# A change to a kernel

A Trainium2 kernel in raw Bass. Each change is traced through the code before it is run; then its result is given, and at the end why.

## The inputs

From the reference program:

~~~python
D_MODEL = 1024
BATCH = 1
SEQ = 256
DEPTH = 1
N_DIFF_HEADS = 4
DIFF_HEAD_DIM = 64
DIFF_V_DIM = 2 * DIFF_HEAD_DIM
DIFF_WIDTH = N_DIFF_HEADS * DIFF_V_DIM
N_MLSTM_HEADS = 4
MLSTM_QK_DIM = 64
MLSTM_V_DIM = 128
MLSTM_WIDTH = N_MLSTM_HEADS * MLSTM_V_DIM
MIX_WIDTH = DIFF_WIDTH + MLSTM_WIDTH
CONV_WIDTH = 4
CHUNK = 64
Q_BLOCK = 128
D_FF = 4 * D_MODEL
ROPE_THETA = 10000.0
EPS = 1e-6
IN_SIZES = (
    N_DIFF_HEADS * 2 * DIFF_HEAD_DIM,
    N_DIFF_HEADS * 2 * DIFF_HEAD_DIM,
    DIFF_WIDTH,
    N_MLSTM_HEADS * MLSTM_QK_DIM,
    N_MLSTM_HEADS * MLSTM_QK_DIM,
    MLSTM_WIDTH,
    MLSTM_WIDTH,
    N_MLSTM_HEADS,
    N_MLSTM_HEADS,
)
IN_WIDTH = sum(IN_SIZES)
IN_OFFSETS = tuple(int(o) for o in np.cumsum(IN_SIZES)[:-1])
CONV_CH = 2 * N_MLSTM_HEADS * MLSTM_QK_DIM
DEPTH_2 = 2
N_HEADS = 16
HEAD_DIM = D_MODEL // N_HEADS
ROPE_DIM = HEAD_DIM // 4
ROPE_THETA_2 = 500000.0
ATTN_SCALE = HEAD_DIM ** -0.5
N_DIL = len(DILATED_PAIRS)
BAND_BLOCK = 128
def setup_inputs(seed=0):
    out = dict(first_inputs(seed))
    for name, value in second_inputs(seed + 1).items():
        if name != "x":
            out[name + "_2"] = value
    return out
def setup_inputs(seed=0):
    import zlib
    import numpy as np
    out = dict(_drawn_inputs(seed))
    spreads = {}
    factors = {'conv_b': 5.146,
     'b_igate': 8.0,
     'lambda_q2': 5.863,
     'lambda_k2': 8.0,
     'a_q_norm_2': 5.524,
     'a_k_norm_2': 6.022,
     'b_q_norm_2': 7.272,
     'b_k_norm_2': 7.165,
     'ffn_conv_b_2': 8.0,
     'lambda_q1': 8.0,
     'lambda_k1': 8.0}
    for name, (base, spread) in spreads.items():
        noise = np.random.default_rng([zlib.crc32(name.encode()), seed]).standard_normal(out[name].shape)
        drawn = base * np.exp(spread * noise) if base else spread * noise
        out[name] = __import__('jax').numpy.asarray(drawn.astype(out[name].dtype))
    for name, factor in factors.items():
        out[name] = (out[name] * factor).astype(out[name].dtype)
    return out
~~~

## The kernel

This version passes the check below. Parts that the changes do not touch are left out, as marked.

~~~python
from contextlib import ExitStack, contextmanager
import numpy as np
import concourse.bass as bass
import concourse.mybir as mybir
F32 = mybir.dt.float32
F32R = mybir.dt.float32r
ALU = mybir.AluOpType
ACT = mybir.ActivationFunctionType
AX = mybir.AxisListType
P = 128
S = 256
TOK = S // P
D = 1024
KT = D // P
HD = 64
# ... lines 16 to 21 left out
VD = 128
# ... lines 23 to 27 left out
ROT = 16
# ... lines 29 to 45 left out
        for to in range(TOK):
# ... lines 47 to 50 left out
    for qt in range(TOK):
        tq = token_at[qt * P:(qt + 1) * P][:, None]
        own = token_at[qt * P:(qt + 1) * P][None, :]
        for g, ks in ((0, token_at[None, :]), (1, own), (2, own)):
# ... lines 55 to 91 left out
class Plan:
# ... lines 93 to 116 left out
    def at(self, s, key, k, i=0):
        per = s.per.get(key, 0) if s.trips > 1 else 0
        v = s.base.get(key, 0) + k
        return v if per == 0 else i * per + v
    def filled(self, s, name, i=0):
        bank, n = s.use[name]
        return self.at(s, ("bank", bank), n + 1, i)
    def free(self, s, name, i=0):
        bank, n = s.use[name]
        return self.at(s, ("bank", bank), n, i)
# ... lines 127 to 136 left out
def turn_stage(name, **more):
    return Stage(name, uses=[(f"h{j}", 4 + j) for j in range(4)], counts={"hiT": 8, **more})
def row_out_quarters():
    return [None] * 3 + ["r2"] + [None] * 3 + ["r3"]
def row_out_uses():
    return [("r0", 0), ("r2", 2), ("r1", 1), ("r3", 3)]
# ... lines 143 to 151 stand in the diff
        uses=[("dq0", 0), ("dq1", 1), ("gate_t", 7), ("dk0", 2), ("dk1", 3)]
        + [("mqk0", 4), ("mqk1", 5), ("mqk2", 6), ("mqk3", 7)]
        + [("dv0", 0), ("dv1", 1), ("gate_m", 4), ("qt0", 6), ("qt1", 7), ("mv0", 2), ("mv1", 3)]
        + [("kt0", 6), ("kt1", 7)],
        quarters=[None] * 3 + ["dq1"] + [None] * 3 + ["dk1"] + [None] * 3 + ["mqk3"]
        + [None] * 3 + ["dv1"] + [None] * 3 + ["mv1"],
        counts={"gates": 5, "lnf": 2, "gate_w": 2, "rot": 4, "cv": 4, "conv": 4, "ecv": 1, "mqk": 2, "dve_step": 12,
                "act_step": 2})
    uses = [("mo0", 4), ("mo1", 5)]
    for u in range(2 * NH1):
        uses += [(f"sA{u}", 0), (f"sB{u}", 1), (f"p{u}", 2), (f"o{u}", 3)]
    for h in range(NH1):
        uses += [(f"m{h}", 6), (f"ls{h}", 7)] + ([(f"lo{h - 1}", 6)] if h else [])
    mix = Stage("mix", uses=uses + [(f"lo{NH1 - 1}", 6)], quarters=[None] * 3 + ["mo1"],
                counts={"prob": 8, "pd": 8, "oms": 12, "wm": 4, "gated": 4, "orstd": 1, "osq": 3,
# ... lines 167 to 220 left out
def blocks_kernel(nc, ins, out, at_const, at_col, at_row):
    plan = make_plan()
    st = plan.stage
    at, filled, free = plan.at, plan.filled, plan.free
    with ExitStack() as ctx:
# ... lines 226 to 229 left out
        ps = ctx.enter_context(nc.psum_tensor("ps", [P, 8, 512], F32))
# ... lines 231 to 241 left out
        hid = sb("hid", [P, 4, S])
        qT = sb("qT", [P, 12, S])
        oT_hi = sb("oT_hi", [P, KT, S], F32R)
        oT_lo = sb("oT_lo", [P, KT, S], F32R)
        kT = sb("kT", [P, 12, S])
        vv = sb("vv", [P, TOK, 1536])
        sm = sb("sm", [P, 2, 512])
        prob = sb("prob", [P, 3, 512])
# ... lines 250 to 273 left out
        ident = const("ident")
        gm = xn[0:4, :, :].rearrange("p t (r s) -> p (t r) s", s=S)
        scaled = o_sb[:, 0, :].rearrange("p (f s) -> p f s", s=S)
        diag = o_sb[:, 1, 0:TOK * P].rearrange("p (t c) -> p t c", t=TOK)
        rbc = o_sb[:, 1, TOK * P:TOK * P + S]
        rope_r = o_sb[:, 1, 512:512 + 64 * TOK].rearrange("p (c t d) -> p c t d", c=2, t=TOK)
        pdf = qT[:, 8:11, :]
# ... lines 281 to 286 stand in the diff
                cell[name] = (sum(m for _, m in cell.values()), n)
            a, m = cell[name]
            return small[:, a:a + m]
        mqkT = kT[:, 4:8, :]
        turned_keys = prob
        lsm = hid[:].rearrange("p (a b) s -> p a (b s)", a=2)
        wmat = u32[:].rearrange("p (a s) -> p a s", a=2)
        def vm(tok):
            return vv[:, tok, 512:512 + 4 * 132].rearrange("p (h c) -> p h c", c=132)
        full = [sem(f"full{b}") for b in range(8)]
        drained = [sem(f"drained{b}") for b in range(8)]
        loaded = [sem(f"loaded{q}") for q in range(SLOTS)]
        hi_done = [sem(f"hi_done{q}") for q in range(SLOTS)]
        lo_done = [sem(f"lo_done{q}") for q in range(SLOTS)]
        used = [sem(f"used{q}") for q in range(SLOTS)]
        s = {n: sem(n) for n in (
# ... lines 303 to 309 stand in the diff
            return drained[stg.use[name][0]], filled(stg, name, i)
        def is_free(stg, name, i=0):
            return drained[stg.use[name][0]], free(stg, name, i)
        def bank(stg, name):
            return stg.use[name][0]
        def was_read(stg, n, i):
            by = stg.released[n]
            if isinstance(by, str):
                return is_full(stg, by, i)
# ... lines 319 to 321 left out
        def after_sum(name, rows_):
            return [[is_drained(st[name], f"{rows_}{2 * t + h}") for h in range(2)] for t in range(TOK)]
# ... lines 324 to 345 left out
        def _(sp):
# ... lines 347 to 360 left out
            def load_rows(stg, i, n0, nq, w, t0):
                for q in range(nq):
# ... lines 363 to 365 left out
                    r0 = (t0 + q) * P
# ... lines 367 to 419 left out
            for b, (t, h) in enumerate(((0, 0), (0, 1), (1, 0), (1, 1))):
                sp.wait_ge(*is_drained(st["ffn_b_tail"], f"acc{2 * t + h}"))
# ... lines 422 to 424 left out
        def units_a(hf):
            mask = const("mask_a", "p (t c) -> p t c", dict(t=TOK))
            for pr in range(4):
                for qt in range(TOK):
                    own = slice(qt * P, (qt + 1) * P)
                    yield dict(k=hf * 4 + pr, qt=qt, W=512, mask=mask[:, qt, :], residues=True,
                               scores=[(0, 256, pr, slice(0, S)), (256, 128, 4 + pr, own), (384, 128, 8 + pr, own)],
                               values=[(0, pr * P), (1, pr * P), (qt, 512 + pr * P), (qt, 1024 + pr * P)])
        def units_b(hf):
            mask = const("causal")
            for pr in range(4):
                for qt in range(TOK):
                    W = (qt + 1) * P
                    yield dict(k=hf * 4 + pr, qt=qt, W=W, mask=mask[:, 2 * P - W:2 * P], residues=False,
                               scores=[(0, W, pr, slice(0, W))], values=[(t, pr * P) for t in range(qt + 1)])
        def units_diff():
            for pr in range(NH1):
# ... lines 442 to 455 stand in the diff
            return 3 * g + 1
        @block.tensor
        def _(pe):
            def await_weights(stg, n, i):
                slot = plan.slot(stg, n)
# ... lines 461 to 466 left out
            def dense_rows(stg, i, n0, names, turned=None, tiles=range(KT), after=None, of=(aT_hi, aT_lo), ready=None):
                for k in tiles:
                    if ready:
                        pe.wait_ge(*ready[k])
                    q, kk = divmod(k, 2)
                    slot = await_weights(stg, n0 + q, i)
                    if turned and kk == 0:
                        pe.wait_ge(*is_drained(st[turned], f"h{q}"))
                    wh, wl = (w[:, slot, kk * 512:(kk + 1) * 512] for w in (w_hi, w_lo))
                    for t in range(TOK):
                        o = ps[:, bank(stg, names[t]), :]
                        if k == 0:
                            pe.wait_ge(*is_free(stg, names[t], i))
                        ah, al = (a[:, k, t * P:(t + 1) * P] for a in of)
                        pe.matmul(o, ah, wh, start=(k == 0), stop=False)
                        pe.matmul(o, ah, wl, start=False, stop=False)
                        last = pe.matmul(o, al, wh, start=False, stop=(k == KT - 1))
                        if k == KT - 1:
                            last.then_inc(full[bank(stg, names[t])], 1)
                    if kk == 1 and q < 3:
                        signal(stg, n0 + q, last)
                    if kk == 1 and after and q in after:
                        after[q]()
            def dense_cols(stg, i, n0, names, turned=None, after=None):
                for q in range(4):
                    slot = await_weights(stg, n0 + q, i)
                    if turned:
                        pe.wait_ge(*is_drained(st[turned], f"h{q}"))
                    for kk in range(2):
                        k = 2 * q + kk
                        for f in range(4):
# ... lines 498 to 500 left out
                            if k == 0:
                                pe.wait_ge(*is_free(stg, names[f], i))
# ... lines 503 to 505 left out
                            if k == KT - 1:
                                last.then_inc(full[bank(stg, names[f])], 1)
# ... lines 508 to 511 left out
            def last_rows(stg, n0, name, t, tiles=range(KT), of=(aT_hi, aT_lo)):
                b = bank(stg, name)
                o = ps[:, b, :]
                for k in tiles:
                    q, kk = divmod(k, 2)
                    slot = await_weights(stg, n0 + q, 0)
                    if k == 0:
                        pe.wait_ge(*is_free(stg, name))
# ... lines 520 to 524 left out
                    if k == KT - 1:
                        last.then_inc(full[b], 1)
                    elif t == TOK - 1 and kk == 1:
                        signal(stg, n0 + q, last)
            def last_down(stg, n0, tiles, t, h, release):
                for f in tiles:
# ... lines 531 to 538 left out
                    if end:
                        last.then_inc(full[2 * t + h], 1)
# ... lines 541 to 554 left out
            def turn(stg, src, order, t, ks):
                for k in ks:
                    b = bank(stg, f"h{k // 2}")
                    if t == 0 and k % 2 == 0:
                        pe.wait_ge(*is_free(stg, f"h{k // 2}"))
# ... lines 560 to 566 left out
                    if t == TOK - 1 and k % 2 == 1:
                        last.then_inc(full[b], 1)
            LOW, HIGH = range(KT // 2), range(KT // 2, KT)
            def turn_x(name, ready, t, ks, order=None):
                pe.wait_ge(*ready[t][ks[0] // (KT // 2)])
                turn(st[name], x, order, t, ks)
            def spread_scale(name):
                stg = st[name]
                pe.wait_ge(s["diag"], at(stg, "diag", 1))
                pe.wait_ge(*is_free(stg, "scale"))
# ... lines 577 to 579 left out
                last.then_inc(full[b], 1)
            def pick_scale(name):
                stg = st[name]
                pe.wait_ge(s["rstd"], at(stg, "rstd", 2))
                pe.wait_ge(*is_free(stg, "scale"))
                b = bank(stg, "scale")
# ... lines 586 to 590 left out
                last.then_inc(full[b], 1)
            def scores(stg, un, u):
                banks = [bank(stg, f"s{h}{u}") for h in "AB"]
                for h in "AB":
                    pe.wait_ge(*is_free(stg, f"s{h}{u}"))
                for j, (c, W, g, keys) in enumerate(un["scores"]):
                    for h in range(2):
                        r = slice(h * HD, (h + 1) * HD)
                        last = pe.matmul(ps[:, banks[h], c:c + W], qT[r, g, un["qt"] * P:(un["qt"] + 1) * P],
                                         kT[r, g, keys], start=True, stop=True)
                        if j == len(un["scores"]) - 1:
# ... lines 602 to 640 stand in the diff
                    b = bank(stg, names[h])
                    pe.wait_ge(*is_free(stg, names[h], i))
                    for j in range(2):
                        for t in range(TOK):
                            last = pe.transpose(ps[:, b, j * S + t * P:j * S + (t + 1) * P],
                                                src[:, t, (2 * h + j) * P:(2 * h + j + 1) * P], ident)
                    last.then_inc(full[b], 1)
            pe.wait_ge(s["ident_in"], 16)
            for ks in (LOW, HIGH):
                for t in range(TOK):
                    turn_x("norm_in1", in_ready, t, ks)
            S_ = st["in1"]
            dense_rows(S_, 0, 0, ("dq0", "dq1"), "norm_in1")
            pe.wait_ge(s["const_in"], 16)
            spread_scale("norm_in1")
            pe.wait_ge(s["gate_w"], at(S_, "gate_w", 2))
            pe.wait_ge(*is_free(S_, "gate_t"))
# ... lines 658 to 664 left out
            last.then_inc(full[7], 1)
# ... lines 666 to 669 left out
            pe.wait_ge(*is_free(S_, "gate_m"))
# ... lines 671 to 674 left out
            last.then_inc(full[4], 1)
# ... lines 676 to 682 left out
            for u in range(n + 3):
                if u == 0:
                    dense_rows(S_, 0, 0, ("mo0", "mo1"), tiles=MO_TILES[0])
                    for nm in ("qt0", "qt1", "kt0", "kt1", "dv0", "dv1"):
                        pe.wait_ge(*is_drained(st["in1"], nm))
                if u < n:
                    pr, qt, W = units[u]["head"], units[u]["tok"], units[u]["W"]
                    for c in range(2):
                        r = slice(c * HD, (c + 1) * HD)
                        pe.wait_ge(*is_free(S_, f"s{'AB'[c]}{u}"))
                        pe.matmul(ps[:, c, 0:W], qT[r, pr, qt * P:(qt + 1) * P], kT[r, pr, 0:W],
                                  start=True, stop=True).then_inc(full[c], 1)
                if u == 0:
                    pe.wait_ge(s["const_ready"], 1)
                    pe.wait_ge(s["mqk"], at(st["in1"], "mqk", 2))
                    for nm in ("mv0", "mv1"):
                        pe.wait_ge(*is_drained(st["in1"], nm))
                h, odd = divmod(u, 2)
                if h < NH1 and not odd:
                    pe.wait_ge(*is_free(S_, f"m{h}"))
                    pe.matmul(ps[:, 6, 0:S], sel[0:4, h, :], gm[0:4, 6, :], start=True, stop=True).then_inc(full[6], 1)
                    r0 = (h % 2) * HD
                    pe.wait_ge(*is_free(S_, f"ls{h}"))
                    kk, qq = mqkT[r0:r0 + HD, 2 + h // 2, :], mqkT[r0:r0 + HD, h // 2, :]
                    pe.matmul(ps[:, 7, 0:S], kk[:, 0:P], qq, start=True, stop=True)
                    pe.matmul(ps[:, 7, S:S + P], kk[:, P:S], qq[:, P:S], start=True, stop=True).then_inc(full[7], 1)
                if 1 <= u < len(MO_TILES):
                    dense_rows(S_, 0, 0, ("mo0", "mo1"), tiles=MO_TILES[u])
                if 2 <= u < n + 2:
                    v = u - 2
                    pe.wait_ge(*is_free(S_, f"p{v}"))
                    pe.wait_ge(s["pd"], at(S_, "pd", v + 1))
                    for t in range(units[v]["tiles"]):
                        last = pe.transpose(ps[:, 2, t * P:(t + 1) * P], pdf[:, v % 3, t * P:(t + 1) * P], ident)
                    last.then_inc(full[2], 1)
                if u >= 3:
                    v = u - 3
                    pe.wait_ge(*is_free(S_, f"o{v}"))
                    pe.wait_ge(*is_drained(S_, f"p{v}"))
# ... lines 722 to 724 left out
                    last.then_inc(full[3], 1)
                if h >= 1 and not odd and h <= NH1:
                    g = h - 1
                    pe.wait_ge(*is_free(S_, f"lo{g}"))
                    pe.wait_ge(*is_drained(S_, f"ls{g}"))
# ... lines 730 to 732 left out
                    pe.matmul(ps[:, 6, 256:385], w[:, 2 * P:3 * P], vm(1)[:, g, 0:129],
                              start=False, stop=True).then_inc(full[6], 1)
# ... lines 735 to 772 left out
            def project_heads(S_, groups, units, turned=None, after=None):
                for g in range(groups):
# ... lines 775 to 777 left out
                    elif turned:
                        dense_rows(S_, 0, n, (f"q{g}0", f"q{g}1"), turned, after=after)
                    else:
                        dense_rows(S_, 0, n, (f"q{g}0", f"q{g}1"), tiles=HIGH)
                    dense_rows(S_, 0, n + 4, (f"k{g}0", f"k{g}1"))
                    turn_heads(S_, (f"qt{g}0", f"qt{g}1"), 0, 4 * g + 2)
                    v = (f"v{g}0", f"v{g}1")
                    if g < groups - 1:
                        dense_rows(S_, 0, n + 8, v, tiles=range(KT - 1))
                        turn_heads(S_, (f"kt{g}0", f"kt{g}1"), 0, 4 * g + 4)
                        dense_rows(S_, 0, n + 8, v, tiles=[KT - 1])
                    else:
                        dense_rows(S_, 0, n + 8, v, tiles=range(KT - 3))
                        turn_heads(S_, (f"kt{g}0", f"kt{g}1"), 0, 4 * g + 4)
                        dense_rows(S_, 0, n + 8, v, tiles=[KT - 3])
                        for nm in (f"kt{g}0", f"kt{g}1"):
                            pe.wait_ge(*is_drained(S_, nm))
                        for u in range(2):
# ... lines 796 to 809 stand in the diff
                of = (oT_hi, oT_lo)
                dense_rows(stg, 0, 0, ("r0", "r2"), tiles=HIGH, of=of, ready=heads_ready([st[f"half_{tag}{n}"] for n in range(2)]))
                last_rows(stg, 4, "r1", 0, of=of)
                turn_x(name, ready, 0, LOW)
                turn_x(name, ready, 1, LOW)
                last_rows(stg, 4, "r3", 1, range(4), of)
                turn_x(name, ready, 0, HIGH)
                last_rows(stg, 4, "r3", 1, range(4, KT), of)
            def ffn(tag):
                name = f"norm_ffn_{tag}"
                ready = after_sum(f"out_{tag}", "r")
# ... lines 821 to 873 left out
        def _(act):
# ... lines 875 to 877 left out
            def split(stg, n, i=0):
# ... lines 879 to 883 left out
                act.activation(w_hi[:, slot, :], w_in[:, slot, :], ACT.Copy).then_inc(hi_done[slot], 1)
# ... lines 885 to 890 left out
            def turned(stg, gain, ks=range(KT)):
                for k in ks:
                    if k % 2 == 0:
                        act.wait_ge(*is_full(stg, f"h{k // 2}"))
                    g = 1.0 if gain is None else gain[:, k:k + 1]
                    o = ps[:, bank(stg, f"h{k // 2}"), (k % 2) * S:(k % 2 + 1) * S]
                    act.activation(aT_hi[:, k, :], o, ACT.Copy, scale=g).then_inc(s["hiT"], 1)
            LOW, HIGH = range(KT // 2), range(KT // 2, KT)
# ... lines 899 to 909 left out
            def keep_scale(stg):
                act.wait_ge(*is_full(stg, "scale"))
                b = bank(stg, "scale")
                act.activation(rbc[:], ps[:, b, 0:S], ACT.Copy).then_inc(drained[b], 1)
            def post_square(out_stage, rows_, t, h):
                n = 2 * t + h
                act.wait_ge(*is_full(out_stage, f"{rows_}{n}"))
                act.activation(hid[:].rearrange("p a b -> p (a b)")[:, h * 512:(h + 1) * 512],
# ... lines 918 to 924 left out
            def first_split(slot):
                act.wait_ge(loaded[slot], 16)
                act.activation(w_hi[:, slot, :], w_in[:, slot, :], ACT.Copy).then_inc(hi_done[slot], 1)
            def exps(stg, un, u):
                W = un["W"]
                for h in range(2):
                    act.wait_ge(*is_drained(stg, f"s{'AB'[h]}{u}"))
                    sc = score_ring[u % 3][:, h, 0:W]
                    act.activation(sc, sc, ACT.Exp, scale=-1.0, bias=stat(f"nmax{u % 2}", 2)[:, h:h + 1],
# ... lines 934 to 955 stand in the diff
                b = bank(stg, name)
                src = ps[:, b, :] if src is None else src
                act.activation(dst, src, ACT.Copy, scale=scale).then_inc(drained[b], 1)
            def evac_q(stg, name, i, j0, scale):
                act.wait_ge(*is_full(stg, name, i))
                b = bank(stg, name)
                v = ps[:, b, :].rearrange("p (j s) -> p j s", j=2)
                last = act.activation(qT[:, j0:j0 + 2, :], v, ACT.Copy, scale=scale)
                last.then_inc(drained[b], 1)
            def evac_k(stg, name, i, j0, scale):
                act.wait_ge(*is_full(stg, name, i))
                b = bank(stg, name)
                act.activation(kT[:, j0:j0 + 2, :], ps[:, b, :].rearrange("p (j s) -> p j s", j=2), ACT.Copy,
                               scale=scale).then_inc(drained[b], 1)
# ... lines 970 to 987 left out
            act.activation(gt_hi[:], gt_in[:], ACT.Copy).then_inc(s["gate_w"], 1)
            act.wait_ge(s["lam"], 1)
            act.activation(stat("elam", 2), stat("dots", 2), ACT.Exp).then_inc(s["lam"], 1)
# ... lines 991 to 1000 left out
            for f in range(4):
                act.wait_ge(*is_drained(S_, f"mqk{f}"))
# ... lines 1003 to 1007 left out
            act.wait_ge(*is_full(S_, "gate_m"))
            act.activation(atok[:, 0, :, :], ps[:, 4, 0:8].rearrange("p (t h) -> p t h", t=2), ACT.Copy)
            act.activation(atok[:, 1, :, :], ps[:, 4, 8:16].rearrange("p (t h) -> p t h", t=2), ACT.Exp,
                           scale=-1.0).then_inc(drained[4], 1)
# ... lines 1012 to 1027 left out
            for u in range(n + 3):
                if u < n:
                    act.wait_ge(*is_drained(S_, f"sB{u}"))
                    if u >= 3:
                        act.wait_ge(s["pd"], at(S_, "pd", u - 2))
                    W = units[u]["W"]
# ... lines 1034 to 1038 left out
                    last.then_inc(s["prob"], 1)
                h, odd = divmod(u, 2)
                if h < NH1 and not odd:
                    if h == 0:
                        act.wait_ge(*is_drained(st["in1"], "gate_m"))
                    act.wait_ge(*is_drained(S_, f"m{h}"))
                    if h >= 2:
                        act.wait_ge(*is_drained(S_, f"ls{h - 2}"))
# ... lines 1047 to 1050 left out
                if 2 <= u < n + 2:
                    v = u - 2
                    act.wait_ge(*is_full(S_, f"p{v}"))
                    if v >= 2:
                        act.wait_ge(*is_full(S_, f"o{v - 2}"))
                    W = units[v]["tiles"] * P
                    act.activation(pts[:, v % 2, 0:W], ps[:, 2, 0:W], ACT.Copy).then_inc(drained[2], 1)
                if u >= 3:
                    v = u - 3
                    un = units[v]
                    act.wait_ge(*is_full(S_, f"o{v}"))
                    act.activation(o_sb[:, un["tok"], un["head"] * P:(un["head"] + 1) * P], ps[:, 3, 0:P],
                                   ACT.Copy).then_inc(drained[3], 1)
                if u in MO_STEPS:
                    split(S_, MO_STEPS.index(u))
                if u in (MO_STEPS[-1] + 1, MO_STEPS[-1] + 2):
                    t = u - MO_STEPS[-1] - 1
                    act.wait_ge(*is_full(S_, f"mo{t}"))
                    act.wait_ge(s["rtok"], at(st["norm_in1"], "rtok", 1))
                    act.activation(sqb[:, t, :], ps[:, 4 + t, :], ACT.Exp, scale=stat("nrstd", 2)[:, t:t + 1])\
                        .then_inc(drained[4 + t], 1)
                    act.wait_ge(*is_drained(S_, f"mo{t}"))
# ... lines 1073 to 1104 left out
            def square_rows(stg, i, n, names):
                for f in range(4):
                    act.wait_ge(*is_drained(stg, names[f], i))
                if stg is not st["mlp_head"] or n > 1:
                    act.wait_ge(s["ulo"], at(stg, "ulo", n - 1, i))
                act.activation(u32[:], hid[:].rearrange("p a b -> p (a b)"), ACT.Square).then_inc(s["u"], 1)
            def hidden_hi(stg, i, n, W=4 * S):
                act.wait_ge(s["u"], at(stg, "u", n, i))
                act.activation(u_hi[:, 0:W], u32[:, 0:W], ACT.Copy).then_inc(s["uhi"], 1)
# ... lines 1114 to 1131 left out
            def project_heads(S_, i, groups, layer, units):
                n = [0]
                nrm = st[f"norm_{'ab'[layer]}"]
                def head_norms(names):
                    if n[0] == 0:
                        act.wait_ge(s["rtok"], at(nrm, "rtok", 1))
                    for t in range(TOK):
                        act.wait_ge(*is_full(S_, names[t], i))
# ... lines 1140 to 1164 left out
            def ffn(tag, layer):
                W = 2 * S
                cw = col(f"cw2{tag}").rearrange("p (j c) -> p j c", c=16)
                def convolve(stg, i, names, j, n):
                    for f in range(4):
                        act.wait_ge(*is_drained(stg, names[f], i))
                        sc = cw[:, bass.ds(j, 1), 4 * f + 2:4 * f + 3].rearrange("p a b -> p (a b)")
                        bi = cw[:, bass.ds(j, 1), 4 * f + 3:4 * f + 4].rearrange("p a b -> p (a b)")
                        act.activation(hid[:, f, :], scaled[:, f, :], ACT.Identity, scale=sc, bias=bi).then_inc(s["cv"], 1)
# ... lines 1174 to 1224 left out
            def out_to_norm(tag):
                stg, nrm = st[f"out_{tag}"], st[f"norm_ffn_{tag}"]
# ... lines 1227 to 1232 left out
                turned(nrm, gain, LOW)
                splits(stg, [5, 6, 7])
                norm_square(ready, 1, 1)
                norm_rstd(nrm, 0)
                norm_rstd(nrm, 1)
                turned(nrm, gain, HIGH)
            for hf in range(2):
                S_ = st[f"half_a{hf}"]
                chain.enter(S_, 0)
                units = list(units_a(hf))
                project_heads(S_, 0, NG, 0, units)
                attention(S_, units)
                chain.leave()
            out_to_norm("a")
            ffn("a", 0)
            S_ = st["ffn_a_tail"]
            ready, nrm = after_sum(S_.name, "acc"), st["norm_b"]
            norm_square(ready, 0, 0)
            norm_square(ready, 1, 0)
            turned(nrm, col("g_b"), LOW)
# ... lines 1253 to 1255 left out
            norm_rstd(nrm, 0)
            norm_rstd(nrm, 1)
            turned(nrm, col("g_b"), HIGH)
            for hf in range(2):
                S_ = st[f"half_b{hf}"]
                chain.enter(S_, 0)
                units = list(units_b(hf))
                project_heads(S_, 0, 1, 1, units)
                attention(S_, units)
                chain.leave()
            out_to_norm("b")
            ffn("b", 1)
        @block.gpsimd
        def _(pool):
            for t in range(TOK):
                last = pool.memset(vm(t)[:, :, VD:VD + 1], 1.0)
            last.then_inc(s["const_ready"], 1)
            S_ = st["mix"]
            for t in range(TOK):
                pool.wait_ge(s["sig"], at(S_, "sig", t + 1))
            for g in range(NH1):
# ... lines 1277 to 1293 stand in the diff
            link = chain.link
            def split(stg, n, i=0):
                if stg.q0 + n + SLOTS >= plan.nq:
                    return
                slot = plan.slot(stg, n)
                dve.wait_ge(hi_done[slot], plan.turn(stg, n, i, SLOTS) + 1)
                dve.tensor_tensor(w_lo[:, slot, :], w_in[:, slot, :], w_hi[:, slot, :].bitcast(F32),
                                  ALU.subtract).then_inc(lo_done[slot], 1)
# ... lines 1302 to 1304 left out
            def turned(stg, gain, ks=range(KT)):
                for k in ks:
# ... lines 1307 to 1309 left out
                    b = bank(stg, f"h{k // 2}")
# ... lines 1311 to 1313 left out
                    if k % 2 == 1:
                        ins_.then_inc(drained[b], 1)
            LOW, HIGH = range(KT // 2), range(KT // 2, KT)
# ... lines 1317 to 1326 left out
            def token_scale(stg, src):
                dve.tensor_copy(stat("rtok", 2), src)
                dve.tensor_scalar(stat("rtok8", 2), src, HD ** -0.5, None, ALU.mult).then_inc(s["rtok"], 1)
                dve.wait_ge(s["rtok"], at(stg, "rtok", 1))
            def post_keep(out_stage, rows_, gain, t, h):
# ... lines 1332 to 1334 left out
                dve.tensor_tensor(xn[:, t, sl], ps[:, b, :], gain[:, sl], ALU.mult).then_inc(drained[b], 1)
# ... lines 1336 to 1340 left out
            def post_add(stg, out_stage, rows_, t):
                dve.wait_ge(s["prstd"], at(stg, "prstd", t + 1))
                for h in range(2):
                    sl = slice(h * 512, (h + 1) * 512)
                    dve.wait_ge(*is_drained(out_stage, f"{rows_}{2 * t + h}"))
                    dve.scalar_tensor_tensor(out=x[:, t, sl], in0=xn[:, t, sl], scalar=stat("prstd", 2)[:, t:t + 1],
                                             in1=x[:, t, sl], op0=ALU.mult, op1=ALU.add).then_inc(s["x_new"], 1)
            def sum_half(out_stage, rows_, t, h):
                b = 2 * t + h
                sl = slice(h * 512, (h + 1) * 512)
                dve.wait_ge(*is_full(out_stage, f"{rows_}{b}"))
                dve.tensor_tensor(x[:, t, sl], ps[:, b, :], x[:, t, sl], ALU.add).then_inc(drained[b], 1)
            def first_split(slot):
                dve.wait_ge(hi_done[slot], 1)
                dve.tensor_tensor(w_lo[:, slot, :], w_in[:, slot, :], w_hi[:, slot, :].bitcast(F32),
                                  ALU.subtract).then_inc(lo_done[slot], 1)
            def maxima(stg, un, u):
                W = un["W"]
                if u >= 3:
                    dve.wait_ge(*is_full(stg, f"pB{u - 3}"))
                for h in range(2):
                    b = bank(stg, f"s{'AB'[h]}{u}")
                    dve.wait_ge(*is_full(stg, f"s{'AB'[h]}{u}"))
                    dve.sem_inc(s["unit"], 1)
                    dve.tensor_tensor_reduce(
                        out=score_ring[u % 3][:, h, 0:W], in0=ps[:, b, 0:W], in1=un["mask"], scale=1.0, scalar=BIG,
                        op0=ALU.add, op1=ALU.min, accum_out=stat(f"nmax{u % 2}", 2)[:, h:h + 1])\
# ... lines 1368 to 1394 stand in the diff
                j = un["tok"] * 8 + un["head"]
                if v >= 2:
                    dve.wait_ge(s["oms"], at(st["mix"], "oms", counted[v - 2]))
                dve.tensor_tensor_reduce(out=rt[:, v % 2, :], in0=o, in1=o, scale=1.0 / VD, scalar=0.0, op0=ALU.mult,
                                         op1=ALU.add, accum_out=stat("oms", 16)[:, j:j + 1]).then_inc(s["oms"], 1)
# ... lines 1400 to 1405 left out
            turned(nrm, col("g_mix"), LOW)
# ... lines 1407 to 1413 left out
            dve.wait_ge(s["gate_w"], 1)
            dve.tensor_tensor(gt_lo[:], gt_in[:], gt_hi[:].bitcast(F32), ALU.subtract).then_inc(s["gate_w"], 1)
# ... lines 1416 to 1419 left out
            dve.tensor_scalar(stat("nrstd", 2), stat("rstd", 2), -1.0, None, ALU.mult).then_inc(s["rtok"], 1)
            dve.wait_ge(s["rows_in"], 16)
            lam = row("lambda").rearrange("p (v d) -> p v d", v=4)
# ... lines 1423 to 1426 left out
            last.then_inc(s["lam"], 1)
# ... lines 1428 to 1437 left out
            dve.wait_ge(s["lam"], 2)
# ... lines 1439 to 1444 left out
            def rotate_full(names, t, dst):
                dve.wait_ge(*is_full(S_, names[t]))
# ... lines 1447 to 1456 left out
                dve.tensor_tensor(w[:, :, 1, :], v[:, :, 0, :], sin.broadcast_to([P, 8, 32]), ALU.mult)\
                    .then_inc(drained[b], 1)
                dve.wait_ge(drained[b], filled(S_, names[t]))
# ... lines 1460 to 1465 left out
            dve.wait_ge(*is_full(S_, "gate_t"))
            dve.wait_ge(*is_drained(st["norm_in1"], "scale"))
            link(dve.tensor_tensor(gi, ps[0:4, 7, 0:S], rbc[0:4, :], ALU.mult))
            dve.tensor_tensor(gm[0:4, 7, :], ps[0:4, 7, S:2 * S], rbc[0:4, :], ALU.mult).then_inc(drained[7], 1)
            dve.wait_ge(*is_drained(S_, "gate_t"))
# ... lines 1471 to 1473 left out
            dve.tensor_tensor(gm[0:4, 1, :], gm[0:4, 0, :], gm[0:4, 6, :], ALU.subtract).then_inc(s["gates"], 1)
# ... lines 1475 to 1488 left out
            for f in range(4):
                dve.wait_ge(*is_full(S_, f"mqk{f}"))
                dve.tensor_tensor(scaled[:, f, :], ps[:, 4 + f, 0:S], rbc[:], ALU.mult).then_inc(drained[4 + f], 1)
# ... lines 1492 to 1513 left out
            def mlstm_head(g):
                dve.wait_ge(*is_full(S_, f"lo{g}"))
                v = ps[:, 6, :].rearrange("p (t c) -> p t c", t=2)
                den = v[:, :, VD:VD + 1]
# ... lines 1518 to 1526 left out
                last.then_inc(drained[6], 1)
# ... lines 1528 to 1538 left out
            for u in range(n + 4):
                if u < n:
                    W = units[u]["W"]
# ... lines 1542 to 1545 left out
                        dve.sem_inc(s["unit"], 1)
# ... lines 1547 to 1559 left out
                if 1 <= u <= n:
                    v = u - 1
                    r = stat(f"rden{v % 2}", 2)
                    W = units[v]["W"]
# ... lines 1564 to 1639 left out
            def project_heads(S_, i, groups, layer, units):
                n = [0]
                def head_norms(names, which, j):
                    for t in range(TOK):
# ... lines 1644 to 1656 left out
                        r1, r2 = (rt[:, c, :].rearrange("p (h d) -> p h d", d=ROT) for c in range(2))
# ... lines 1658 to 1680 left out
            def ffn(tag):
                W = 2 * S
# ... lines 1683 to 1803 left out
def lay_out(inputs):
# ... lines 1805 to 1808 left out
    unit = {n: np.asarray(v) for n, v in inputs.items()}
# ... lines 1810 to 1839 left out
    return packed, at_col, np.ascontiguousarray(np.concatenate(list(rows.values()))[None], dtype=np.float32), at_row
# ... lines 1841 to 1860 left out
~~~

## The check

Each version is built for the chip and then run in the instruction-level simulator with its race detector on. The run must end, and the outputs must be finite and agree with the reference within bounds. A version can fail by a data race, a semaphore race, a deadlock, NaN or inf, wrong values, a read of memory that it has not written, or a refusal by the build. The simulator fills memory that was never written with NaN and refuses most reads of bytes that still belong to an earlier tile.

## Change 1, to the kernel above

~~~diff
--- before.py
+++ after.py
@@ -143,9 +143,11 @@
 def attention_uses(n):
     out = []
     for u in range(n):
-        out += [(f"sA{u}", 2 * (u % 2)), (f"sB{u}", 2 * (u % 2) + 1), (f"pA{u}", 4), (f"pB{u}", 5), (f"o{u}", 6 + u % 2)]
+        out += [(f"sA{u}", 2 * (u % 2)), (f"sB{u}", 2 * (u % 2) + 1), (f"pA{u}", 4), (f"pB{u}", 5)]
+        if u % 2:
+            out.append((f"o{u // 2}", 6 + u // 2 % 2))
     return out
-ATTENTION_COUNTS = {"prob": 16, "rd": 8, "pn": 16, "ohi": 8}
+ATTENTION_COUNTS = {"prob": 16, "rd": 8, "bc": 4, "ohi": 4, "olo": 4}
 def make_plan():
     in1 = Stage(
         "in1",
@@ -281,6 +283,10 @@
         gi = qT[0:4, 11, :]
         score_ring = (sm[:], xq[:], sqb[:])
         turned_ring = (prob[:, 0:2, :], pts[:])
+        pdf = qT[:, 8:11, :]
+        gi = qT[0:4, 11, :]
+        sums_over = [hid[:, j, :] for j in range(2)]
+        headed = [hid[:, 2 + j, :] for j in range(2)]
         cell = {}
         def stat(name, n=1):
             if name not in cell:
@@ -303,7 +309,7 @@
             "x_in0", "x_in1", "ident_in", "cols_in", "const_in", "rows_in", "gate_in", "stored", "ln_norm", "ln_post", "hiT", "mh", "ms", "rstd", "diag", "rtok", "conv", "act_step", "dve_step",
             "gates", "lnf", "rot", "cv", "ecv", "mqk", "sig", "gated", "prob", "pd", "oms", "wm",
             "orstd", "osq", "sq", "ms8", "rs8", "silu", "u", "uhi", "ulo", "msq", "pms", "prstd", "x_new",
-            "lam", "const_ready", "gate_w", "unit", "rd", "pn", "ohi")}
+            "lam", "const_ready", "gate_w", "unit", "rd", "bc", "ohi", "olo")}
         def is_full(stg, name, i=0):
             return full[stg.use[name][0]], filled(stg, name, i)
         def is_drained(stg, name, i=0):
@@ -442,14 +448,11 @@
                 for qt in range(TOK):
                     yield dict(tok=qt, head=pr, W=(qt + 1) * P, tiles=qt + 1,
                                values=[(t, vv[:, t, pr * P:(pr + 1) * P]) for t in range(qt + 1)])
-        def heads_of(psum, un):
-            o = psum[:, 0:P]
-            return o.rearrange("p (r s c) -> p r s c", s=4, c=16) if un["residues"] else o
         def heads_to(a, un):
-            v, qt = a[:, un["k"], :], un["qt"]
-            if un["residues"]:
-                return v.rearrange("p (c s r) -> p r s c", s=4, r=4)[:, 2 * qt:2 * qt + 2, :, :]
-            return v[:, qt * P:(qt + 1) * P]
+            v = a[:, un["k"], :]
+            return v.rearrange("p (c s r) -> p r s c", s=4, r=4) if un["residues"] else v
+        def heads_from(a, un):
+            return a.rearrange("p (r s c) -> p r s c", s=4, c=16) if un["residues"] else a
         MO_TILES = ((0, 1, 2), (3,), (4,), (5,), (6,), (7,))
         MO_STEPS = tuple(u for q in range(4) for u, tiles in enumerate(MO_TILES) if 2 * q + 1 in tiles)
         def oms_at_head(g):
@@ -602,39 +605,47 @@
                             last.then_inc(full[banks[h]], 1)
             def attention(stg, units, v_names, behind):
                 n = len(units)
-                for u in range(2, n + 3):
+                for u in range(2, n + 2):
                     if u < n:
                         scores(stg, units[u], u)
-                    if 2 <= u < n + 2:
-                        v = u - 2
+                    if u <= n:
+                        v = u - 1
                         for h in range(2):
                             b = bank(stg, f"p{'AB'[h]}{v}")
                             pe.wait_ge(*is_free(stg, f"p{'AB'[h]}{v}"))
-                            pe.wait_ge(s["pn"], at(stg, "pn", 2 * v + h + 1))
+                            pe.wait_ge(s["prob"], at(stg, "prob", 2 * v + h + 1))
                             for t in range(len(units[v]["values"])):
                                 last = pe.transpose(ps[:, b, t * P:(t + 1) * P],
                                                     score_ring[v % 3][:, h, t * P:(t + 1) * P], ident)
                             last.then_inc(full[b], 1)
-                    if u >= 3:
-                        v = u - 3
-                        b = bank(stg, f"o{v}")
-                        pe.wait_ge(*is_free(stg, f"o{v}"))
+                    if u >= 2:
+                        v = u - 2
+                        j, qt = divmod(v, 2)
+                        b = bank(stg, f"o{j}")
+                        if qt == 0:
+                            pe.wait_ge(*is_free(stg, f"o{j}"))
                         for h in "AB":
                             pe.wait_ge(*is_drained(stg, f"p{h}{v}"))
                         if v == 0:
                             for nm in v_names:
                                 pe.wait_ge(*is_drained(stg, nm))
                         values = units[v]["values"]
-                        for j, (t, c) in enumerate(values):
+                        for m, (t, c) in enumerate(values):
                             for h in range(2):
-                                last = pe.matmul(ps[h * HD:(h + 1) * HD, b, 0:P], vv[:, t, c + h * HD:c + (h + 1) * HD],
-                                                 turned_ring[v % 2][:, h, j * P:(j + 1) * P],
-                                                 start=(j == 0), stop=(j == len(values) - 1))
-                        last.then_inc(full[b], 1)
+                                pe.matmul(ps[h * HD:(h + 1) * HD, b, qt * P:(qt + 1) * P],
+                                          vv[:, t, c + h * HD:c + (h + 1) * HD],
+                                          turned_ring[v % 2][:, h, m * P:(m + 1) * P],
+                                          start=(m == 0), stop=(m == len(values) - 1))
+                        pe.wait_ge(s["rd"], at(stg, "rd", v + 1))
+                        last = pe.matmul(ps[:, b, S + qt * P:S + (qt + 1) * P],
+                                         stat(f"rden{v % 3}", 2).unsqueeze(2).broadcast_to([P, 2, HD]), ident,
+                                         start=True, stop=True)
+                        if qt == 1:
+                            last.then_inc(full[b], 1)
                     if u in behind:
                         behind[u]()
             def heads_ready(halves):
-                return [is_drained(halves[k // 4], f"o{2 * (k % 4) + 1}") for k in range(KT)]
+                return [(s["olo"], at(halves[k // 4], "olo", k % 4 + 1)) for k in range(KT)]
             def turn_heads(stg, names, i, n_rot, src=xq):
                 pe.wait_ge(s["rot"], at(stg, "rot", n_rot, i))
                 for h in range(2):
@@ -796,14 +807,10 @@
                             scores(S_, units[u], u)
                             dense_rows(S_, 0, n + 8, v, tiles=[KT - 2 + u])
             def next_queries(stg):
-                def tiles(ks):
-                    return lambda: dense_rows(stg, 0, 0, ("q00", "q01"), tiles=ks)
-                return {8: tiles((0, 1)), 9: tiles((2, 3))}
+                return {8: lambda: dense_rows(stg, 0, 0, ("q00", "q01"), tiles=LOW)}
             def first_out(tag):
-                def tiles(ks):
-                    return lambda: dense_rows(st[f"out_{tag}"], 0, 0, ("r0", "r2"), tiles=ks, of=(oT_hi, oT_lo),
-                                              ready=heads_ready([st[f"half_{tag}{n}"] for n in range(2)]))
-                return {8: tiles((0, 1)), 9: tiles((2, 3))}
+                return {8: lambda: dense_rows(st[f"out_{tag}"], 0, 0, ("r0", "r2"), tiles=LOW, of=(oT_hi, oT_lo),
+                                              ready=heads_ready([st[f"half_{tag}{n}"] for n in range(2)]))}
             def project_out(tag):
                 stg, name = st[f"out_{tag}"], f"norm_ffn_{tag}"
                 ready = after_sum(f"out_{tag}", "r")
@@ -934,22 +941,24 @@
                                    accum_out=stat(f"den{u % 2}", 2)[:, h:h + 1]).then_inc(s["prob"], 1)
             def attention(stg, units):
                 n = len(units)
-                for u in range(1, n + 3):
-                    if 2 <= u < n + 2:
-                        v = u - 2
+                for u in range(1, n + 4):
+                    if u < n:
+                        exps(stg, units[u], u)
+                    if u <= n:
+                        v = u - 1
                         W = len(units[v]["values"]) * P
                         b = bank(stg, f"pA{v}")
                         act.wait_ge(*is_full(stg, f"pA{v}"))
-                        if v >= 2:
-                            act.wait_ge(*is_full(stg, f"o{v - 2}"))
                         act.activation(turned_ring[v % 2][:, 0, 0:W], ps[:, b, 0:W], ACT.Copy).then_inc(drained[b], 1)
-                    if u < n:
-                        exps(stg, units[u], u)
-                    if u >= 3:
-                        v = u - 3
-                        b = bank(stg, f"o{v}")
-                        act.wait_ge(*is_full(stg, f"o{v}"))
-                        act.activation(heads_to(oT_hi, units[v]), heads_of(ps[:, b, :], units[v]), ACT.Copy)\
+                    if u >= 3 and u % 2:
+                        j = (u - 3) // 2
+                        act.wait_ge(*is_full(stg, f"o{j}"))
+                        act.activation(sums_over[j % 2], ps[:, bank(stg, f"o{j}"), S:2 * S], ACT.Copy)\
+                            .then_inc(s["bc"], 1)
+                    if u >= 4 and u % 2 == 0:
+                        j = (u - 4) // 2
+                        act.wait_ge(*is_drained(stg, f"o{j}"))
+                        act.activation(heads_to(oT_hi, units[2 * j]), heads_from(headed[j % 2], units[2 * j]), ACT.Copy)\
                             .then_inc(s["ohi"], 1)
             def evac_v(stg, name, i, dst, scale, src=None):
                 act.wait_ge(*is_full(stg, name, i))
@@ -1277,17 +1286,16 @@
                 pool.wait_ge(s["oms"], at(S_, "oms", oms_at_head(g)))
                 o = o_sb[:, :, 512 + g * P:512 + (g + 1) * P]
                 pool.tensor_tensor(o, o, sqb[:, :, g * P:(g + 1) * P], ALU.mult).then_inc(s["gated"], 1)
-            def normalise(stg, units):
-                for u, un in enumerate(units):
-                    pool.wait_ge(s["rd"], at(stg, "rd", u + 1))
-                    for h in range(2):
-                        p_ = score_ring[u % 3][:, h, 0:un["W"]]
-                        pool.tensor_scalar(p_, p_, stat(f"rden{u % 2}", 2)[:, h:h + 1], None, ALU.mult)\
-                            .then_inc(s["pn"], 1)
+            def low_parts(stg, units):
+                for j in range(3):
+                    un = units[2 * j]
+                    pool.wait_ge(s["ohi"], at(stg, "ohi", j + 1))
+                    pool.tensor_tensor(heads_to(oT_lo, un), heads_from(headed[j % 2], un),
+                                       heads_to(oT_hi, un).bitcast(F32), ALU.subtract).then_inc(s["olo"], 1)
             for hf in range(2):
-                normalise(st[f"half_a{hf}"], units_a(hf))
+                low_parts(st[f"half_a{hf}"], list(units_a(hf)))
             for hf in range(2):
-                normalise(st[f"half_b{hf}"], units_b(hf))
+                low_parts(st[f"half_b{hf}"], list(units_b(hf)))
         @block.vector
         def _(dve):
             chain = Chain(dve, "dve_step")
@@ -1368,27 +1376,30 @@
                         .then_inc(drained[b], 1)
             def attention(stg, units):
                 n = len(units)
-                for u in range(1, n + 3):
+                for u in range(1, n + 4):
                     if 2 <= u < n:
                         maxima(stg, units[u], u)
-                    if 1 <= u <= n:
+                    if u <= n:
                         v = u - 1
-                        dve.wait_ge(s["prob"], at(stg, "prob", 2 * v + 2))
-                        dve.reciprocal(stat(f"rden{v % 2}", 2), stat(f"den{v % 2}", 2)).then_inc(s["rd"], 1)
-                    if 2 <= u < n + 2:
-                        v = u - 2
                         W = len(units[v]["values"]) * P
                         b = bank(stg, f"pB{v}")
+                        dve.wait_ge(s["prob"], at(stg, "prob", 2 * v + 2))
+                        dve.reciprocal(stat(f"rden{v % 3}", 2), stat(f"den{v % 2}", 2)).then_inc(s["rd"], 1)
                         dve.wait_ge(*is_full(stg, f"pB{v}"))
-                        if v >= 2:
-                            dve.wait_ge(*is_full(stg, f"o{v - 2}"))
                         dve.tensor_copy(turned_ring[v % 2][:, 1, 0:W], ps[:, b, 0:W]).then_inc(drained[b], 1)
-                    if u >= 3:
-                        v = u - 3
-                        b = bank(stg, f"o{v}")
-                        dve.wait_ge(s["ohi"], at(stg, "ohi", v + 1))
-                        dve.tensor_tensor(heads_to(oT_lo, units[v]), heads_of(ps[:, b, :], units[v]),
-                                          heads_to(oT_hi, units[v]).bitcast(F32), ALU.subtract).then_inc(drained[b], 1)
+                    if u >= 3 and u % 2:
+                        j = (u - 3) // 2
+                        b = bank(stg, f"o{j}")
+                        dve.wait_ge(s["bc"], at(stg, "bc", j + 1))
+                        if j >= 2:
+                            dve.wait_ge(s["olo"], at(stg, "olo", j - 1))
+                        dve.tensor_tensor(headed[j % 2], ps[:, b, 0:S], sums_over[j % 2], ALU.mult)\
+                            .then_inc(drained[b], 1)
+                un = units[n - 2]
+                dve.wait_ge(s["ohi"], at(stg, "ohi", n // 2))
+                dve.wait_ge(s["olo"], at(stg, "olo", n // 2 - 1))
+                dve.tensor_tensor(heads_to(oT_lo, un), heads_from(headed[(n // 2 - 1) % 2], un),
+                                  heads_to(oT_hi, un).bitcast(F32), ALU.subtract).then_inc(s["olo"], 1)
             def sum_square(un, v, counted):
                 dve.wait_ge(*is_drained(st["mix"], f"o{v}"))
                 o = o_sb[:, un["tok"], un["head"] * P:(un["head"] + 1) * P]
~~~

### Trace

1. The diff in order.
- `attention_uses`: banks 4 and 5 still take `pA{u}` and `pB{u}`. `o` becomes one use per pair of units, in banks 6 and 7. Counts `pn` goes, `bc`, `olo` come, `ohi` is 4.
- Views: `pdf` and `gi` are stated again; `sums_over` and `headed` lie on `hid`.
- Semaphores: `pn` out, `bc` and `olo` in.
- `heads_to` spans both token tiles, `heads_from` is new.
- PE `attention`: loop `range(2, n + 2)`, transposes of `u-1`, values of `u-2`, plus a matmul that spreads `rden`. `heads_ready` moves to `olo`.
- `next_queries` and `first_out`: one callback at 8.
- ACT `attention`: `exps` first, evacuation of `pA{u-1}`, a copy to `sums_over`, a copy to `oT_hi`.
- Pool: `normalise` becomes `low_parts`.
- DVE `attention`: reciprocal into `rden{v % 3}`, evacuation of `pB{u-1}`, the product, one final low part.

2. Bank numbers. `units_a` yields 4 pairs times 2 tiles, so n = 8. The uses are `pA0`..`pA7` in bank 4, `pB0`..`pB7` in bank 5, `o0`, `o2` in bank 6 and `o1`, `o3` in bank 7. A pair writes columns 0..255 for values and 256..511 for the scales, 512 fp32, which is exactly one bank.

3. The spreading matmul. The stationary operand is `[P, 2, HD]` with 128 columns, the moving one `ident`. Row c, column s gives `rden[s, c // 64]`, the scale for head `c // 64` and query s. That matches the values rows `h * HD`. The bank's bits are cleared by each `start=True`, but the qt=0 group is complete before qt=1 starts, and the two heads sit in different quadrants. The algebra and the accumulation hold.

4. The removed waits on `o{v - 2}`. Does `turned_ring[v % 2]` get overwritten while values of v-2 read it? On PE, values of v-2 stand at iteration v and the transposes of v at iteration v+1. The Trainium skill's TensorE page states that MATMULs complete in program order, so `is_full(stg, f"pA{v}")` covers those reads. Closed for every v whose transposes are issued.

5. Which v are issued? The first PE trip in `half_a0` has u = 2:
- `scores(stg, units[2], 2)` goes to banks 0 and 1.
- `if u <= n: v = u - 1` gives v = 1.
- `if u >= 2: v = u - 2` gives v = 0.
A middle trip u = 5 transposes 4 and multiplies 3. Trip u = 8 transposes 7 and multiplies 6. The last, u = 9, only multiplies 7. The transposes therefore cover v = 1..7, seven units, while values cover 0..7. The old loop took `v = u - 2` from u = 2 and so covered 0..7.

6. Is unit 0 transposed elsewhere? The end of PE `project_heads` prints `for u in range(2):` with only `scores(S_, units[u], u)` and `dense_rows(..., tiles=[KT - 2 + u])`. That function ends there, and `next_queries` follows. The unprinted lines are unchanged. They served a version in which the loop itself filled `pA0` and `pB0` once each, so an extra fill there would have upset the exact bank counts of the passing version. No printed line now transposes unit 0.

7. What waits on it? Let a be the number of bank 4 uses before `pA0`, counted from the plan's start, all drained.
- ACT at u = 1: `exps(stg, units[1], 1)`, then v = 0 and `act.wait_ge(*is_full(stg, f"pA0"))`, full[4] >= a+1.
- PE at u = 2, v = 1, h = 0: `pe.wait_ge(*is_free(stg, f"pA1"))`, drained[4] >= a+1.
- drained[4] reaches a+1 only by ACT's activation behind its wait.
- full[4] reaches a+1 only by PE's transposes behind PE's wait.
Each waits on the other. DVE at u = 1 likewise waits for `is_full(stg, f"pB0")`, bank 5, which PE has not filled. Could `free` be laxer for `pA1`? `free` returns the use's own index n, which is one above that of `pA0`, and the half stage appears with trip index 0. The value is a+1 and the cycle stands.

8. Could anything before that point release it? `scores` of unit 2 needs `sA0` and `sB0` drained by the maxima, which need neither `pA0` nor `pB0`. PE thus reaches the `pA1` wait and stays. Nothing later on the PE queue can supply the missing increment, and no schedule changes this.

9. The lower-part count. Pool adds 3 to `olo`, for j = 0, 1, 2. DVE waits for `ohi` 4 and `olo` 3 before adding the fourth, so two engines increment `olo` in a fixed order. The total 4 matches the plan. `heads_ready` asks for `k % 4 + 1`, at most 4. Closed.

10. The rings on `hid`. `headed[0]` is rewritten for j = 2 after `olo` 1, and Pool reached that after `ohi` 1, so both readers are finished. `sums_over[0]` is rewritten by ACT at u = 7, after its wait for `o0` drained at u = 4, the DVE product that read it. Both close by printed waits.

11. `rden{v % 3}`. DVE writes slot v after having passed `pB{v-1}` full, whose transposes follow the spreading matmul of v-3 on PE. Safe. `rden2` adds two columns to `small`, whose width is on a left-out line; the growth is 8 bytes a partition.

12. Weighing. The new product path, its rings and its counters hold on paper. The moved transposes do not: advancing them by one step without starting the loop at 1 drops unit 0. The stall in step 7 comes in the first attention stage, before the new `hid` views are used and before any wrong value can be stored. The forecast is a hang there, with PE, ACT and DVE waiting on banks 4 and 5. A build refusal over the unseen width of `small` remains a small alternative.

Verdict before the run: it deadlocks (chance of passing: 3 in 100).

### Result

The version was refused by the build.

~~~text
AssertionError: matmul: the stationary operand (lhsT) lowers to [[256, 128], [1, 2], [0, 64]], which must be a [K, M] pattern with exactly one free dimension (got 3 dims including the partition dim); slice or rearrange lhsT so its free dims merge (the compiler back end: "RHS AP can only have one free dimension")
  line 1869, in kernel: blocks_kernel(nc, args, out, at_const, at_col, at_row)
  line 460, in blocks_kernel: @block.tensor
  line 851, in _: attention(S_, units, v, next_queries(st["half_a1"]))
  line 640, in attention: last = pe.matmul(ps[:, b, S + qt * P:S + (qt + 1) * P],
~~~

## Trying a fix

The message names the stationary operand of the spreading matmul: `unsqueeze(2).broadcast_to([P, 2, HD])` lowers to partitions `[256, 128]` and two free dims, `[1, 2]` and `[0, 64]`. Steps 1 and 0 cannot merge, so the change's line needs one matmul per head, each repeating one column 64 times into its own 64 PSUM rows. The refusal hides two faults. Steps 5 to 7 found the missing transposes of unit 0; PE must start at 1, without repeating `scores` of unit 1. And `range(1, n + 4)` on ACT and DVE reaches u = 11 for n = 8, where j = (11 - 3) // 2 = 4 asks for `o4`, but the uses end at `o3`. Both loops must stop after u = 10, which still serves j = 0..3.

~~~diff
--- before.py
+++ after.py
@@ -606,6 +606,6 @@
             def attention(stg, units, v_names, behind):
                 n = len(units)
-                for u in range(2, n + 2):
-                    if u < n:
+                for u in range(1, n + 2):
+                    if 2 <= u < n:
                         scores(stg, units[u], u)
                     if u <= n:
@@ -638,7 +638,8 @@
                                           start=(m == 0), stop=(m == len(values) - 1))
                         pe.wait_ge(s["rd"], at(stg, "rd", v + 1))
-                        last = pe.matmul(ps[:, b, S + qt * P:S + (qt + 1) * P],
-                                         stat(f"rden{v % 3}", 2).unsqueeze(2).broadcast_to([P, 2, HD]), ident,
-                                         start=True, stop=True)
+                        for h in range(2):
+                            last = pe.matmul(ps[h * HD:(h + 1) * HD, b, S + qt * P:S + (qt + 1) * P],
+                                             stat(f"rden{v % 3}", 2)[:, h:h + 1].broadcast_to([P, HD]), ident,
+                                             start=True, stop=True)
                         if qt == 1:
                             last.then_inc(full[b], 1)
@@ -942,5 +943,5 @@
             def attention(stg, units):
                 n = len(units)
-                for u in range(1, n + 4):
+                for u in range(1, n + 3):
                     if u < n:
                         exps(stg, units[u], u)
@@ -1377,5 +1378,5 @@
             def attention(stg, units):
                 n = len(units)
-                for u in range(1, n + 4):
+                for u in range(1, n + 3):
                     if 2 <= u < n:
                         maxima(stg, units[u], u)
~~~

Each stationary pattern now has one free dimension of 64, and the two outputs fill the same 128 rows. PE fills `pA0` and `pB0` once, while `scores` still runs once per unit. The `bc` and `ohi` counts stay at 4, and no loop names `o4`. The second matmul carries the increment, after the first in queue order. Remaining risks are the unseen width of `small` and unseen users of `hid` between the halves; a pass is more likely than not. Chance of passing: 72 in 100.

The patched version passed the check.

The run confirms that the build accepts the patched version and that it ends in the simulator with outputs in bounds; it was not run on a chip. The patch cures the build fault with the same rows and columns as before, and gives up only the single spreading matmul, now two. One matmul per head is not the only cure, though: a copy of the scales into 128 adjacent columns would also have one free dimension. The start at u = 1 and the two shortened ranges were tested together, so no run shows that each was needed; the printed lines do.

## Why change 1 failed

Here that would be 0 * 64 = 0, against a head step of 1 between the two adjacent columns that `stat` returns. That a stationary operand may have only one free dimension comes from the message. Before the change no printed matmul read `rden`: Pool applied it as a per-partition scalar in `normalise`.

Two more rules decide the faults behind the refusal. A bank use needs its fill on PE before anything can drain it, so a loop with `v = u - 1` that alone makes the fills has to include the trip u = 1. A loop may ask only for uses that the plan holds; at u = 11 the old bound asks for a fifth pair where `attention_uses(8)` makes four.

On a chip. The build refuses this version, so no program exists and nothing reaches a chip.

The trace in hindsight. Step 3 went wrong where it wrote "The stationary operand is `[P, 2, HD]` with 128 columns" and took that for a legal operand. It counted elements and did not write out the steps that the printed `unsqueeze(2).broadcast_to` gives. Its closing words on the algebra and the accumulation are right: the patched version computes the same values in the same rows. Other stationary operands printed in full, such as `sel[0:4, h, :]` and `kk[:, 0:P]`, have a single free dimension.

Step 12 named a build refusal only over the width of `small`, which is not what the message reports.

The cycle of steps 5 to 8 follows from the printed code, but was not run, because the build stopped first. The patched version fills `pA0` and `pB0` at u = 1, and its run ended. The verdict ranked a real fault ahead of one met earlier.

Step 12 also said that the new product path and its counters "hold on paper", and that is false. Steps 9 and 10 checked the counts and rings for the four pairs and did not follow `range(1, n + 4)` to its last trip. On ACT that trip looks up a missing use, also while the kernel is being traced. The PE block stands before those of ACT and DVE and is traced before them, so its message came first.

To carry over. When a change feeds a matmul a broadcast view as its stationary operand, write out the step and count of each free dimension and check that they merge into one, since an element count of 128 does not show it. Do this before tracing waits, because a build refusal comes before any hang. Then follow each changed loop through its first and last trip on every engine.
